# A change to a kernel

A Trainium2 kernel in Tile for eight cores. Each change is traced through the code before it is run; then its result is given, and at the end why.

## The inputs

From the reference program:

~~~python
D_MODEL = 1024
BATCH = 1
SEQ = 512
DEPTH = 1
CHUNK = 64
MEM_LEN = 256
NORM_EPS = 1e-6
GN_EPS = 1e-5
LRU_W = 512
LRU_BLOCKS = 8
LRU_BW = LRU_W // LRU_BLOCKS
CONV_W = 4
LRU_C = 8.0
CA_HEADS = 8
CA_HD = 64
CA_PREV = 8
CA_BAND = (CA_PREV + 1) * CHUNK
REL_CLIP = 128
RET_HEADS = 8
RET_HD = 64
RET_VD = 64
DIFF_HEADS = 4
DIFF_HD = 64
DIFF_VD = 2 * DIFF_HD
Q_BLOCK = 128
MX_HEADS = 4
MX_HD = 128
N_GROUPS = 4
EXP_PER_GROUP = 8
N_EXPERTS = N_GROUPS * EXP_PER_GROUP
TOP_K = 2
D_EXPERT = 512
MOE_BLOCK = 256
N_BRANCH = 4
BRANCH_W = 512
SPLIT_WIDTHS = (
    LRU_W, LRU_W,
    CA_HEADS * CA_HD, CA_HEADS * CA_HD, CA_HEADS * CA_HD,
    RET_HEADS * RET_HD, RET_HEADS * RET_HD, RET_HEADS * RET_VD, RET_HEADS * RET_VD,
    DIFF_HEADS * 2 * DIFF_HD, DIFF_HEADS * 2 * DIFF_HD, DIFF_HEADS * DIFF_VD,
    N_BRANCH * D_MODEL,
)
IN_COLS = sum(SPLIT_WIDTHS)
kernel_name = "hybrid_lru_chunkattn_retention_diffattn_hmoe"
~~~

The reference program's inputs, by name, type and shape, before any split over the cores:

~~~text
x: bfloat16 [1, 512, 1024]
mem: bfloat16 [1, 256, 1024]
norm_mix: bfloat16 [1, 1024]
w_in: bfloat16 [1, 1024, 10240]
conv_w: bfloat16 [1, 4, 512]
conv_b: bfloat16 [1, 512]
lru_wa: bfloat16 [1, 8, 64, 64]
lru_ba: bfloat16 [1, 512]
lru_wx: bfloat16 [1, 8, 64, 64]
lru_bx: bfloat16 [1, 512]
lru_lambda: bfloat16 [1, 512]
ca_rel_bias: bfloat16 [1, 8, 257]
diff_lambda: bfloat16 [1, 4, 64]
diff_subln: bfloat16 [1, 128]
w_branch: bfloat16 [1, 4, 512, 1024]
w_out: bfloat16 [1, 1024, 1024]
norm_mem: bfloat16 [1, 1024]
mem_norm: bfloat16 [1024]
w_mq: bfloat16 [1, 1024, 512]
w_mk: bfloat16 [1, 1024, 512]
w_mv: bfloat16 [1, 1024, 512]
w_mo: bfloat16 [1, 512, 1024]
norm_ffn: bfloat16 [1, 1024]
w_group: bfloat16 [1, 1024, 4]
b_group: bfloat16 [1, 4]
w_router: bfloat16 [1, 1024, 32]
b_router: bfloat16 [1, 32]
w1: bfloat16 [1, 32, 1024, 512]
w3: bfloat16 [1, 32, 1024, 512]
w2: bfloat16 [1, 32, 512, 1024]
final_norm: bfloat16 [1024]
~~~

## The kernel

This version passes the check below. Parts that the changes do not touch are left out, as marked.

~~~python
import numpy as np
import ml_dtypes
import concourse.bass as bass
from concourse import mybir
BF = mybir.dt.bfloat16
FH = mybir.dt.float16
F32 = mybir.dt.float32
U32 = mybir.dt.uint32
ALU = mybir.AluOpType
ACT = mybir.ActivationFunctionType
AX = mybir.AxisListType
ALLC = ("core_a", "core_b", "hbm")
GROUPS = [list(range(8))]
NEG = -1.0e30
CAP = 72
LOW = min(CAP, 64)
PAIR = 128
NXB = -(-(512 - LOW) // LOW)
def input_shard_spec():
    return {
        "conv_w": (None, None, ALLC),
        "conv_b": (None, ALLC),
# ... lines 23 to 56 left out
def kernel(tc, ins, outs):
    nc = tc.nc
    cb_d, dec_d, pc_d = _consts(nc)
    V, S, G, PE = nc.vector, nc.scalar, nc.gpsimd, nc.tensor
    mm = PE.matmul
    def stt(out, in0, scalar, in1, op0, op1, **kw):
        return V.scalar_tensor_tensor(out, in0, scalar, in1, op0, op1, **kw)
    with tc.sbuf_pool(name="base", bufs=1) as base, \
         tc.sbuf_pool(name="arena", bufs=1) as ar, \
         tc.psum_pool(name="ps", bufs=6) as pp:
        def ps(shape, dt=F32):
            return pp.tile(shape, dt, tag="ps", bufs=6, name="ps")
        def warm(n):
            pw = ps([128, 512])
            for _ in range(n):
                mm(pw[:], wz[:, 0:128], wz[:])
        def T(shape, dt, name):
            return base.tile(shape, dt, name=name)
        KB = 1024
        class Region:
            def __init__(self, start, size):
                self.start, self.end, self.cur = start, start + size, start
            def __call__(self, shape, dt, name, bufs=1, tag=None):
                n = int(np.prod(shape[1:])) * mybir.dt.size(dt)
                n = (n + 31) // 32 * 32
                o = self.cur
                self.cur += n * bufs
                assert self.cur <= self.end, (name, self.cur, self.end)
                return ar.tile(shape, dt, name=name, tag=tag or name, bufs=bufs, offset=o)
        RB = Region(0, 64 * KB)
# ... lines 87 to 92 left out
        ew = [None] * 4
        mo = None
        def load_expert(reg, e, a=None):
            a = a or reg([128, 8, 1024], BF, f"w13_{e}")
            c = reg([128, 4, 1024], BF, f"w2_{e}")
            nc.sync.dma_start(out=a[:, :, 0:512], in_=ins["w1"][0, e].rearrange("(k p) n -> p k n", p=128))
            nc.sync.dma_start(out=a[:, :, 512:1024], in_=ins["w3"][0, e].rearrange("(k p) n -> p k n", p=128))
            nc.sync.dma_start(out=c[:], in_=ins["w2"][0, e].rearrange("(k p) n -> p k n", p=128))
            ew[e] = (a, c)
        cb = T([128, 1152], BF, "cb")
        ident, jrev, abase = cb[:, 0:128], cb[:, 128:256], cb[:, 256:768]
# ... lines 104 to 118 left out
        id2 = T([128, 128], BF, "id2")
        wz = T([128, 512], FH, "wz")
        onesf = T([64, 128], F32, "onesf")
        junk = T([128, 2], F32, "junk")
        lg = T([128, 40], F32, "lg")
        thr = T([128, 16], F32, "thr")
        it32 = T([128, 96], F32, "it32")
        ith = T([128, 4, CAP], FH, "ith")
        sy = T([128, 8, 3, 64], FH, "sy")
        sg = T([128, 8, 4, 64], FH, "sg")
# ... lines 129 to 132 left out
        G_MEM, G_FFN, G_FIN = 0, 8, 16
        CB, CS = 64 * KB, 100 * KB
        if True:
            RX = Region(CB, 16 * KB)
            R1 = Region(CB + 16 * KB, CS - 16 * KB)
            RL = Region(CB, 16 * KB)
            Q = R1
            ET = mybir.EngineType
            mo = tc.manual_schedule(engines={ET.SP, ET.Activation, ET.DVE, ET.PE})
            mo.__enter__()
            ms = tc.manual_schedule(engines={ET.Pool})
            ms.__enter__()
            hi64 = slice(64, 128)
            xin = RX([128, 4, 1024], BF, "xin")
            for t in range(4):
# ... lines 148 to 154 left out
            nc.scalar.dma_start(out=pmix[:], in_=ins["norm_mix"][0].rearrange("(a b) -> a b", a=8))
            nc.scalar.dma_start(out=lamc[hi64], in_=ins["lru_lambda"][0].unsqueeze(1))
            for i, nm in enumerate(("conv_b", "lru_ba", "lru_bx")):
                nc.sync.dma_start(out=prow[29 + i:30 + i, 64:128], in_=ins[nm][:, :])
            nc.sync.dma_start(out=prow[25:29, 64:128], in_=ins["conv_w"][0])
            nc.sync.dma_start(out=cb[:, 128:1152], in_=cb_d[:, 128:1152])
            pid = nc.sync.partition_id()
            V.memset(wz[:], 0.0)
            V.memset(mh[:], -0.5)
            V.memset(onesf[:], 1.0)
            V.memset(junk[:], 1.0)
            for i in range(18):
                pw = ps([128, 512])
                mm(pw[:], wz[:, 0:128], wz[:])
            cq = Q([128, 512], FH, "cq")
            ck = Q([128, 512], FH, "ck")
# ... lines 171 to 188 left out
            G.dma_start(out=wlr[64:128, 1, 64:128], in_=ins["lru_wx"][0, 0])
            for i, nm in enumerate(("norm_mem", "norm_ffn")):
                G.dma_start(out=prow[8 * i:8 * i + 8, :], in_=ins[nm][0].rearrange("(a b) -> a b", a=8))
            G.dma_start(out=prow[16:24, :], in_=ins["final_norm"][:].rearrange("(a b) -> a b", a=8))
            G.dma_start(out=prow[24:25, :], in_=ins["diff_subln"][:, :])
            frd = nc.dram_tensor("frow_d", [640], BF)
            off = dict(ax=0, ag=512, bq=1024, bk=1536, bv=2048, cq=2560, ck=3072, cv=3584, cg=4096, dq=4608, dk=5120, dv=5632, g=6144)
            def wsl(start, n):
                return ins["w_in"][0, :, bass.ds(start, n)].rearrange("(k p) n -> p k n", p=128)
            brev = Q([128, 512], BF, "brev")
            w1t = Q([128, 8, 128], BF, "wi1")
# ... lines 200 to 204 left out
            def load2(wt, lo, hi):
                nc.sync.dma_start(out=wt[:, :, 0:64], in_=wsl(pid * 64 + off[lo], 64))
                nc.sync.dma_start(out=wt[:, :, 64:128], in_=wsl(pid * 64 + off[hi], 64))
            nc.sync.dma_start(out=pc[:], in_=pc_d[bass.ds(pid, 1)].rearrange("a p c -> (a p) c"))
            load2(w3t, "bq", "dq")
            load2(w4t, "bk", "dk")
# ... lines 211 to 216 left out
            def rstd_pow(out, ssum, n, eps):
                t = base.tile(list(ssum.shape), F32, tag="rsm", bufs=4, name="rsm")
                V.tensor_scalar(t[:], ssum, 1.0 / n, eps, ALU.mult, ALU.add)
                G.tensor_tensor(out, t[:], mh[0:ssum.shape[0], 0:ssum.shape[1]], ALU.pow)
# ... lines 221 to 223 left out
            for t in range(4):
                if t % 2 == 1:
                    S.activation(xn[:, t], xin[:, t], ACT.Square, accum_out=ssx[:, t:t + 1])
                else:
                    stt(xn[:, t], xin[:, t], 1.0, xin[:, t], ALU.mult, ALU.mult, accum_out=ssx[:, t:t + 1])
            V.tensor_copy(identh[:], ident)
            V.tensor_scalar(id2[:], ident, 2.0, None, ALU.mult)
            ptm = ps([128, 8], BF)
            PE.transpose(ptm[:], pmix[:], ident[0:8, 0:8])
            for h in range(2):
                rstd_pow(rx[:, 2 * h:2 * h + 2], ssx[:, 2 * h:2 * h + 2], 1024.0, 1e-6)
# ... lines 235 to 238 left out
            G.tensor_copy(frow[:, 0:384], rel[:, 256:257].to_broadcast([1, 384]))
            rev = bass.AP(tensor=rel[:].tensor, offset=rel[:, 256:257].offset, ap=[rel[:].ap[0], (-1, 257)])
            G.tensor_copy(frow[:, 383:640], rev)
            G.dma_start(out=frd[:].unsqueeze(0), in_=frow[:])
            mmem = Q([128, 8], BF, "mmem")
            G.dma_start(out=mmem[:], in_=ins["mem_norm"][:].rearrange("(p k) -> p k", k=8))
# ... lines 245 to 248 left out
            G.dma_start(out=wrt[:, :, 4:36], in_=ins["w_router"][0].rearrange("(k p) n -> p k n", p=128))
            nc.sync.dma_start(out=brev[:], in_=bass.AP(tensor=frd, offset=0, ap=[(1, 128), (1, 512)]))
            nc.sync.dma_start(out=wgt[:], in_=wsl(pid * 512 + off["g"], 512))
            dec = Q([128, 512], F32, "dec")
# ... lines 253 to 258 left out
            nc.sync.dma_start(out=wmv[:], in_=ins["w_mv"][0].rearrange("(p k) n -> p k n", k=8))
            nc.sync.dma_start(out=xmy[:], in_=ins["x"][0, bass.ds(pid * 64, 64), :])
            wb = ins["w_branch"][0]
            nc.sync.dma_start(out=wab[0:64], in_=wb[1].rearrange("(r p) n -> p r n", p=64))
# ... lines 263 to 270 left out
            for t in range(4):
                for k in range(8):
                    PE.transpose(pts[k // 2][:, k % 2, 128 * t:128 * t + 128], xn[:, t, 128 * k:128 * k + 128], identh[:])
            for k in range(8):
                if k in (2, 3, 6):
                    S.activation(hT[:, k], pts[k // 2][:, k % 2], ACT.Copy, scale=gmix[:, k:k + 1])
                else:
                    V.tensor_scalar(hT[:, k], pts[k // 2][:, k % 2], gmix[:, k:k + 1], None, ALU.mult)
            def proj(wt):
                p = ps([128, 512])
                for k in range(8):
                    mm(p[:], wt[:, k], hT[:, k], start=(k == 0), stop=(k == 7))
                return p
            islope = Q([128, 128], BF, "islope")
            dcw = Q([128, 4, 128], FH, "dcw")
            vv = Q([128, 4, 256], FH, "vv")
            def s8(ap):
                return ap.rearrange("p (s c) -> p s c", s=8)
            p = proj(w3t)
            S.mul(bq[0:64], p[0:64], 0.125)
            V.tensor_scalar(dq[hi64], p[hi64], 0.125, None, ALU.mult)
            V.tensor_scalar(islope[:], ident, pc[:, 0:1], None, ALU.mult)
            p = proj(w4t)
            S.copy(bdk[:], p[:])
            def params():
                pt = ps([128, 48], BF)
                PE.transpose(pt[:], prow[:], ident[0:48, 0:48])
                V.tensor_copy(prm[:], pt[:])
                V.tensor_scalar(lr[hi64, 6:8], prm[hi64, 30:32], 0.5, None, ALU.mult)
                for j in range(4):
                    V.tensor_scalar(dcw[:, j], ident, prm[:, 25 + j:26 + j], None, ALU.mult)
                V.tensor_scalar(sub8[:], prm[:, 24:25], 0.8, None, ALU.mult)
            nsp = lr[hi64, 5:6]
            sp_ = Q([128, 8], F32, "sp_")
            def lc(i):
                return sp_[hi64, i:i + 1]
            def f_sp0():
                stt(lc(0), lamc[hi64], -1.0, lamc[hi64], ALU.mult, ALU.min)
                S.activation(lc(1), lc(0), ACT.Exp)
                V.tensor_scalar(lr[hi64, 3:4], lamc[hi64], -1.0, 0.0, ALU.mult, ALU.max)
            def f_sp1():
                V.tensor_scalar(lc(2), lc(1), 2.0, None, ALU.add)
                V.reciprocal(lc(3), lc(2))
                stt(lc(4), lc(1), 2.0, lc(3), ALU.mult, ALU.mult)
                S.activation(lc(5), lc(4), ACT.Exp)
                V.tensor_scalar(lc(6), lc(1), 1.0, None, ALU.add)
            def f_sp2():
                V.tensor_tensor(lc(2), lc(6), lc(5), ALU.add)
                V.tensor_tensor(lc(0), lc(6), lc(5), ALU.subtract)
                V.reciprocal(lc(3), lc(2))
                V.tensor_tensor(lc(0), lc(0), lc(3), ALU.mult)
                stt(lc(4), lc(0), 2.0, lc(4), ALU.mult, ALU.add)
            def f_sp3():
                V.tensor_tensor(lr[hi64, 4:5], lc(4), lr[hi64, 3:4], ALU.add)
                V.tensor_scalar(nsp, lr[hi64, 4:5], -4.0, None, ALU.mult)
            def f_p1():
                p = proj(w1t)
                S.copy(xr[hi64, 3:515], p[hi64])
                V.tensor_copy(cq[0:64], p[0:64])
            cgt = Q([128, 4, 64], F32, "cgt")
            cgs = Q([128, 4, 64], F32, "cgs")
            def f_v(t):
                p = ps([128, 320])
                for k in range(8):
                    mm(p[:], hT[:, k, 128 * t:128 * t + 128], wvt[:, k], start=(k == 0), stop=(k == 7))
                if t % 2 == 0:
                    S.copy(vv[:, t], p[:, 0:256])
                else:
                    V.tensor_copy(vv[:, t], p[:, 0:256])
                S.activation(cgt[:, t], p[:, 256:320], ACT.Tanh, scale=0.5)
                stt(cgs[:, t], cgt[:, t], 1.0, p[:, 256:320], ALU.add, ALU.mult)
            def f_conv():
                p = ps([128, 512])
                for j in range(4):
                    mm(p[:], dcw[:, j], xr[:, j:j + 512], start=(j == 0), stop=(j == 3))
                S.activation(xc[hi64], p[hi64], ACT.Identity, bias=prm[hi64, 29:30])
# ... lines 347 to 351 left out
            def f_lru1():
                pr, pi = ps([128, 512]), ps([128, 512])
                mm(pr[:], wlr[:, 0], xc[:])
                mm(pi[:], wlr[:, 1], xc[:])
                S.activation(tr[hi64], pr[hi64], ACT.Tanh, bias=lr[hi64, 6:7], scale=0.5)
                S.activation(ti[hi64], pi[hi64], ACT.Tanh, bias=lr[hi64, 7:8], scale=0.5)
            def f_lru2():
                S.activation(av[hi64], tr[hi64], ACT.Exp, bias=nsp, scale=nsp)
                S.activation(tt_[hi64], tr[hi64], ACT.Tanh, bias=nsp, scale=nsp)
                S.activation(tr[hi64], av[hi64], ACT.Square)
                stt(cv[hi64], ti[hi64], 1.0, xc[hi64], ALU.add, ALU.mult)
            def f_lru3():
                stt(tt_[hi64], tr[hi64], 1.0, tt_[hi64], ALU.add, ALU.mult)
            def f_lru4():
                S.activation(tr[hi64], tt_[hi64], ACT.Sqrt, scale=-0.25)
            def f_lru5():
                V.tensor_tensor(cv2[hi64], cv[hi64], tr[hi64], ALU.mult)
            def f_lru6():
                V.tensor_tensor_scan(hs[hi64], av[hi64], cv2[hi64], 0.0, ALU.mult, ALU.add)
            def f_lru7():
                stt(sy[hi64, :, 0, :], s8(hs[hi64]), 0.5, s8(g1[hi64]), ALU.mult, ALU.mult)
            def f_p2():
                p = proj(w2t)
                V.tensor_copy(xg[hi64], p[hi64])
                S.mul(ck[0:64], p[0:64], 0.125)
                G.tensor_tensor(g1[hi64], xg[hi64], xg[hi64], ALU.mult)
                G.tensor_scalar(g2[hi64], g1[hi64], 0.044715, 1.0, ALU.mult, ALU.add)
                G.tensor_tensor(g1[hi64], g2[hi64], xg[hi64], ALU.mult)
            def f_gelu():
                S.activation(g2[hi64], g1[hi64], ACT.Tanh, scale=0.7978845608028654)
            def f_gelu2():
                stt(g1[hi64], g2[hi64], 1.0, xg[hi64], ALU.add, ALU.mult)
            def f_gate(j):
                p = ps([128, 512])
                for k in range(8):
                    mm(p[:], wgt[:, k, 128 * j:128 * j + 128], hT[:, k], start=(k == 0), stop=(k == 7))
                S.activation(sg[:, :, j, :], s8(p[:]), ACT.Tanh, scale=0.5)
# ... lines 389 to 394 left out
            def A1(n):
                w, i = tiles[n]
                nk = 128 * (i + 1)
                if i == 3:
                    pos[w] = pp.tile([128, 512], F32, tag="ac", bufs=2, name="ac")
                qt, bl, br = (bq, jrev, brev[:]) if w == 0 else (dq, islope[:], abase)
                sp = ps([128, 512])
                mm(sp[:, 0:nk], qt[:, 128 * i:128 * i + 128], bdk[:, 0:nk], start=True, stop=False)
                mm(sp[:, 0:nk], bl, br[:, 512 - nk:512], start=False, stop=True)
                V.tensor_reduce(sts[n][:, 0:1], sp[:, 0:nk], axis=AX.X, op=ALU.max, negate=True)
                S.activation(pes[n % 3][:, 0:nk], sp[:, 0:nk], ACT.Exp, bias=sts[n][:, 0:1], accum_out=sts[n][:, 1:2])
            def A2(n):
                nk = 128 * (tiles[n][1] + 1)
                V.reciprocal(sts[n][:, 2:3], sts[n][:, 1:2])
                V.tensor_scalar(pns[n % 3][:, 0:nk], pes[n % 3][:, 0:nk], sts[n][:, 2:3], None, ALU.mult)
            def B(n):
                w, i = tiles[n]
                nk = 128 * (i + 1)
                ptp = ps([128, 512], FH)
                for kb in range(i + 1):
                    PE.transpose(ptp[:, 128 * kb:128 * kb + 128], pns[n % 3][:, 128 * kb:128 * kb + 128], identh[:])
                if n in (0, 4, 5, 6):
                    S.copy(pTs[n % 3][:, 0:nk], ptp[:, 0:nk])
                else:
                    V.tensor_copy(pTs[n % 3][:, 0:nk], ptp[:, 0:nk])
            def C(n):
                w, i = tiles[n]
                for kb in range(i + 1):
                    lv = vv[:, kb, 0:128] if w == 0 else vv[:, kb, 128:256]
                    mm(pos[w][:, 128 * i:128 * i + 128], lv, pTs[n % 3][:, 128 * kb:128 * kb + 128], start=(kb == 0), stop=(kb == i))
                if i == 0:
                    if w == 0:
                        S.copy(sy[0:64, :, 0, :], s8(pos[w][0:64]))
                    else:
                        S.copy(sy[:, :, 2, :], s8(pos[w][:]))
            sd = Q([128, 4, 512], FH, "sd")
            dtab = dec
            on0 = Q([128, 4, 64], F32, "on0")
            on = Q([128, 4, 2, 64], FH, "on")
            def f_ret1(kb):
                nq = 512 - 128 * kb
                sp = ps([128, 512])
                mm(sp[:, 0:nq], ck[:, 128 * kb:128 * kb + 128], cq[:, 128 * kb:512])
                V.tensor_tensor(sd[:, kb, 0:nq], sp[:, 0:nq], dtab[:, 0:nq], ALU.mult)
            def f_ret2():
# ... lines 440 to 452 left out
                G.tensor_tensor(rc[:], rct[:], mh[:, 0:4], ALU.pow)
                return po, ba, rc
            def f_ret2b(po, ba, rc):
                nmr = Q([128, 4], F32, "nmr")
                stt(nmr[:], ba[:, :, 0], -1.0, rc[:], ALU.mult, ALU.mult)
                for i in range(4):
                    S.activation(on0[:, i], po[:, i], ACT.Identity, bias=nmr[:, i:i + 1], scale=rc[:, i:i + 1])
            def f_ret2c():
                for d in range(2):
                    stt(on[:, :, d], on0[:], 0.5, cgs[:], ALU.mult, ALU.mult)
            def f_ret3():
                ptp = ps([128, 512], FH)
                for i in range(4):
                    PE.transpose(ptp[:, 128 * i:128 * i + 128], on[:, i].rearrange("p a b -> p (a b)"), identh[:])
                V.tensor_copy(sy[:, :, 1, :], s8(ptp[:]))
            msm = Q([128, 2], F32, "msm")
# ... lines 469 to 471 left out
            def f_mem1():
                S.activation(mT[:].rearrange("p a b -> p (a b)"), memt[:], ACT.Square, accum_out=msm[:, 0:1])
                rstd_pow(msm[:, 1:2], msm[:, 0:1], 1024.0, 1e-6)
                V.tensor_copy(mmf[:], mmem[:])
            def f_mem2a():
                V.tensor_scalar(memn, memt[:], msm[:, 1:2], None, ALU.mult)
            def f_mem2b():
                for kh in range(2):
                    pt = ps([128, 4, 128], FH)
                    for k4 in range(4):
                        PE.transpose(pt[:, k4], memn.rearrange("p (c k) -> p k c", k=8)[:, 4 * kh + k4], identh[:])
                    V.tensor_tensor(mT[:, 4 * kh:4 * kh + 4], pt[:], mmf[:, 4 * kh:4 * kh + 4].unsqueeze(2).to_broadcast([128, 4, 128]), ALU.mult)
            def f_mem3():
                pk = ps([128, 2, 128])
                for k in range(8):
                    mm(pk[:, 0], wmk[:, k], mT[:, k], start=(k == 0), stop=(k == 7))
                for k in range(8):
                    mm(pk[:, 1], mT[:, k], wmv[:, k], start=(k == 0), stop=(k == 7))
                S.copy(skv[:].rearrange("p (a b) -> p a b", a=2), pk[:])
            def f_x():
                pt = ps([128, 8, 64], BF)
                for k in range(8):
                    PE.transpose(pt[:, k], xmy[:, 128 * k:128 * k + 128], ident[0:64, 0:64])
                S.copy(xT[:], pt[:])
            dl = Q([128, 8], F32, "dl")
            dlt = Q([128, 64], F32, "dlt")
            def f_dlam1():
                for i in range(2):
                    stt(dlt[:], dlam[:, 2 * i], 1.0, dlam[:, 2 * i + 1], ALU.mult, ALU.mult, accum_out=dl[:, i:i + 1])
                S.activation(dl[:, 2:4], dl[:, 0:2], ACT.Exp)
            def f_dlam2():
                V.tensor_sub(dl[:, 4:5], dl[:, 3:4], dl[:, 2:3])
                V.tensor_scalar(nlam[:], dl[:, 4:5], 0.2, None, ALU.subtract)
# ... lines 505 to 526 left out
        with tc.collective(replica_groups=GROUPS, shared_outs=[ry[:], rg[:], rkv[:]], sems=3) as cc:
            s1, s2, s3 = cc.sems
            cc.remote_dma_broadcast_einops(ry[:], sy[:], remote_sem=s3, rearrange="R p S j c -> S p R j c")
            f_gate(3)
            S.copy(wmo[0:1, 0, 0:1], ident[0:1, 0:1])
            V.memset(lg[:], NEG)
            G.iota(thr[:], pattern=[[LOW, 16]], base=0, channel_multiplier=0, allow_small_or_imprecise_dtypes=True)
            G.iota(it32[:], pattern=[[1, 96]], base=0, channel_multiplier=0, allow_small_or_imprecise_dtypes=True)
            for e in range(4):
                V.tensor_scalar(ith[:, e], it32[:, 0:CAP], -1.0 if e % 2 else 1.0, float(CAP) if e % 2 else 1.0, ALU.mult, ALU.add)
            wmqh = wmq[:].bitcast(FH)
            for k in range(8):
# ... lines 539 to 544 left out
            RE = Region(CB, 16 * KB)
            E2 = Region(CB + 40 * KB, 24 * KB)
            R2 = Region(CB + 64 * KB, 27 * KB)
            Q = RE
            load_expert(Region(CB + 16 * KB, 24 * KB), 1)
            E3 = Region(0, 24 * KB)
            def fl(t):
                return t[:].rearrange("p a b -> p (a b)")
            def gk(b):
                return rg[:, 2 * b:2 * b + 2].rearrange("p r j c -> p (r j c)")
            ryv = ry[:].rearrange("p (h m) j c -> p h m j c", m=2)
            od = Q([128, 4, 64], F32, "od")
# ... lines 557 to 564 left out
            def ab(d):
                ds_ = slice(128 * d, 128 * d + 128)
                for r in range(8):
                    mm(pb[:, d], wab[0:64, r, ds_], ry[0:64, r, 0, :], start=(r == 0), stop=(r == 7))
                    mm(pa[:, d], wab[hi64, r, ds_], ry[hi64, r, 0, :], start=(r == 0), stop=(r == 7))
# ... lines 570 to 580 left out
            rd = Q([64, 4, 64], F32, "rd")
            V.tensor_tensor(rd[:], ident[0:64, 0:64].unsqueeze(1).to_broadcast([64, 4, 64]), sv[:].unsqueeze(2).to_broadcast([64, 4, 64]), ALU.mult)
        if True:
            prd = ps([128, 256])
# ... lines 585 to 592 left out
            po = [pp.tile([128, 4, 64], F32, tag="ac", bufs=2, name="ac") for _ in range(2)]
# ... lines 594 to 604 left out
            Q = R2
# ... lines 606 to 608 left out
            for d in range(8):
                pz = po[d // 4][:, d % 4]
                mm(pz, id2[:], xT[:, d], start=True, stop=False)
                for k in range(8):
                    mm(pz, wout[:, k, 128 * d:128 * d + 128], mg[:, k], start=False, stop=(k == 7))
            S.mul(x1h[:, 0:4], po[0][:], 0.5)
            V.tensor_scalar(x1h[:, 4:8], po[1][:], 0.5, None, ALU.mult)
# ... lines 616 to 619 left out
            def gain(col):
                return prm[:, col:col + 8].unsqueeze(2).to_broadcast([128, 8, 64])
            def norm_sums(sq):
                pn_ = ps([128, 1])
                for hh in range(2):
                    for d in range(8):
                        mm(pn_[64 * hh:64 * hh + 64, :], sq[:, d], ones[:, 0:1], start=(d == 0), stop=(d == 7))
                return pn_
            pq = ps([128, 4, 64])
            for h in range(4):
# ... lines 630 to 642 left out
            px = [pp.tile([128, 4, 64], F32, tag="ac", bufs=2, name="ac") for _ in range(2)]
# ... lines 644 to 650 left out
            for hh in range(2):
                V.reciprocal(sm[:, 6 + hh:7 + hh], sm[:, 4 + hh:5 + hh])
                V.tensor_scalar(pmn[:, hh], pm[:, hh], sm[:, 6 + hh:7 + hh], None, ALU.mult)
                for mb in range(2):
                    PE.transpose(ptm[:, 2 * hh + mb], pmn[:, hh, 128 * mb:128 * mb + 128], identh[:])
            S.copy(pmT[:, 0:2], ptm[:, 0:2])
            V.tensor_copy(pmT[:, 2:4], ptm[:, 2:4])
            pom = ps([128, 4, 64])
# ... lines 659 to 661 left out
            om = Q([128, 4, 64], FH, "om")
            S.copy(om[:], pom[:])
            x2 = Q([128, 8, 64], F32, "x2")
            xh = Q([128, 8, 64], FH, "xh")
# ... lines 666 to 668 left out
            for d in range(8):
                pz = px[d // 4][:, d % 4]
                mm(pz, identh[:], x1h[:, d], start=True, stop=False)
                mm(pz, identh[:], x1l[:, d], start=False, stop=False)
                for k in range(4):
                    mm(pz, wmo[:, k, 128 * d:128 * d + 128], om[:, k], start=False, stop=(k == 3))
            def gainh(col, hh):
                return prm[:, col + 4 * hh:col + 4 * hh + 4].unsqueeze(2).to_broadcast([128, 4, 64])
            for hh in range(2):
                h4 = slice(4 * hh, 4 * hh + 4)
                S.copy(x2[:, h4], px[hh][:])
                S.activation(sq2[:, h4], x2[:, h4], ACT.Square)
                V.tensor_tensor(xh[:, h4], x2[:, h4], gainh(G_FFN, hh), ALU.mult)
            for hh in range(2):
                h4 = slice(4 * hh, 4 * hh + 4)
                V.tensor_tensor(xg2[:, h4], x2[:, h4], gainh(G_FFN, hh), ALU.mult)
                if hh == 0:
# ... lines 686 to 688 left out
            for d in range(8):
                PE.transpose(ptt[64 * (d // 4):64 * (d // 4) + 64, d % 4], xh[:, d], identh[:])
            r2 = Q([128, 1], F32, "n2r")
            rstd_pow(r2[:], pn2[:], 1024.0, 1e-6)
# ... lines 693 to 696 left out
            for hh in range(2):
                for d in range(8):
                    mm(plg[64 * hh:64 * hh + 64], xh[:, d], wrt[:, d], start=(d == 0), stop=False)
                for d in range(8):
                    mm(plg[64 * hh:64 * hh + 64], xl[:, d], wrt[:, d], start=False, stop=(d == 7))
            rT = Q([128, 8, 512], FH, "rT")
            rW = Q([128, 8, 4], F32, "rW")
            rM = Q([128, 8, 4], BF, "rM")
# ... lines 705 to 718 left out
            el = Q([128, 4, 8], F32, "el")
            V.tensor_tensor(el[:], lg[:, 8:40].rearrange("p (g e) -> p g e", g=4), ngm[:].unsqueeze(2).to_broadcast([128, 4, 8]), ALU.add)
            em = Q([128, 8], F32, "em")
            ei = Q([128, 8], U32, "ei")
            elf = el[:].rearrange("p g e -> p (g e)")
            V.max(em[:], elf)
            V.max_index(ei[:], em[:], elf)
            wv = Q([128, 6], F32, "wv")
            V.tensor_sub(wv[:, 0:1], em[:, 1:2], em[:, 0:1])
            S.activation(wv[:, 1:2], wv[:, 0:1], ACT.Exp)
            S.activation(junk[:, 0:1], junk[:, 1:2], ACT.Silu)
            eif = Q([128, 2], F32, "eif")
            V.tensor_copy(eif[:], ei[:, 0:2])
            sM = Q([128, 32], BF, "sM")
            sM1 = Q([128, 32], F32, "sM1")
            V.tensor_scalar(sM1[:], it32[:, 0:32], eif[:, 0:1], None, ALU.is_equal)
            stt(sM[:], it32[:, 0:32], eif[:, 1:2], sM1[:], ALU.is_equal, ALU.add)
            stt(wv[:, 2:3], wv[:, 1:2], 1.0, ng[:, 1:2], ALU.add, ALU.mult)
            V.reciprocal(wv[:, 3:4], wv[:, 2:3])
            V.tensor_tensor(wv[:, 4:5], wv[:, 3:4], wv[:, 1:2], ALU.mult)
            sW = Q([128, 32], F32, "sW")
            sW1 = Q([128, 32], F32, "sW1")
            V.tensor_scalar(sW1[:], it32[:, 0:32], eif[:, 0:1], wv[:, 3:4], ALU.is_equal, ALU.mult)
            V.tensor_scalar(sW[:], it32[:, 0:32], eif[:, 1:2], wv[:, 4:5], ALU.is_equal, ALU.mult)
            V.tensor_add(sW[:], sW[:], sW1[:])
            w13_2 = E2([128, 8, 1024], BF, "w13_2")
            V.tensor_copy(w13_2[0:1, 0, 0:1], sW[0:1, 0:1])
            load_expert(E2, 2, w13_2)
            load_expert(E3, 3)
            warm(10)
            with tc.collective(replica_groups=GROUPS, shared_outs=[rT[:], rM[:], rW[:]], sems=3) as cc:
                s1, s2, s3 = cc.sems
                cc.remote_dma_broadcast_einops(rT[:], tS[:], remote_sem=s1, repeat="R p f -> S p R f")
                cc.remote_dma_broadcast_einops(rM[:], sM[:].rearrange("p (s g) -> p s g", s=8), remote_sem=s2, rearrange="R p S g -> S p R g")
                cc.remote_dma_broadcast_einops(rW[:], sW[:].rearrange("p (s g) -> p s g", s=8), remote_sem=s3, rearrange="R p S g -> S p R g")
                cc.wait_inc(s2, 16, acquire=[rM[:]])
                cc.wait_inc(s1, 16, acquire=[rT[:]])
                cc.wait_inc(s3, 16, acquire=[rW[:]])
            Q = Region(24 * KB, 32 * KB)
            R3 = Region(CB + 16 * KB, 24 * KB)
            R4 = Region(CB + 40 * KB, 24 * KB)
            ovf = Region(56 * KB, 8 * KB)([128, 8, 8, 64], FH, "ovf")
            for d in range(8):
                S.copy(ovf[:, d].rearrange("p s c -> p (s c)"), wz[:])
            msk = rM
            pcnt = ps([128, 4])
            for r in range(8):
                mm(pcnt[:], blk, msk[:, r], start=(r == 0), stop=(r == 7))
            ppos = ps([128, 8, 4])
            mm(ppos[:], tri, msk[:], start=True, stop=False)
            for r in range(7):
                mm(ppos[:, r + 1:8], blk, msk[:, r].unsqueeze(1).to_broadcast([128, 7 - r, 4]), start=False, stop=(r == 6))
            slot = Q([128, 8, 4], FH, "slot")
            smn = Q([128, 8, 4], FH, "smn")
            cnt = Q([128, 2, 2], F32, "cnt")
            lim = Q([128, 2, 2], F32, "lim")
            oh = Q([128, 8, 4, CAP], FH, "oh")
            xe = Q([128, 8, 4 * CAP], FH, "xe")
            def onehot(o, it, sl, r, rows=slice(0, 128)):
                V.tensor_tensor(o[rows, r], it[rows], sl[rows, r].unsqueeze(2).to_broadcast([rows.stop - rows.start, 4, CAP]), ALU.is_equal)
            V.tensor_copy(cnt[:], pcnt[:].rearrange("p (a b) -> p a b", a=2))
            stt(slot[:], ppos[:], 1.0, msk[:], ALU.add, ALU.mult)
            onehot(oh, ith, slot, 0)
            psum2 = Q([128, 2], F32, "psum2")
            V.tensor_tensor(psum2[:], cnt[:, :, 0], cnt[:, :, 1], ALU.add)
            V.tensor_scalar(psum2[:], psum2[:], float(PAIR), float(LOW - CAP), ALU.is_gt, ALU.mult)
            V.tensor_scalar(lim[:], psum2[:].unsqueeze(2).to_broadcast([128, 2, 2]), float(CAP), None, ALU.add)
            limv = lim[:].rearrange("p a b -> p (a b)")
            V.tensor_tensor(smn[:], slot[:], limv.unsqueeze(1).to_broadcast([128, 8, 4]), ALU.is_le)
            V.tensor_tensor(smn[:], smn[:], slot[:], ALU.mult)
            acc = [ps([128, 4 * CAP]) for _ in range(6)] + [pp.tile([128, 4 * CAP], F32, tag="ac", bufs=2, name="ac") for _ in range(2)]
            def gmm(d, r):
                mm(acc[2 * d][:], rT[0:64, r, 128 * d:128 * d + 128], oh[0:64, r].rearrange("p e c -> p (e c)"), start=(r == 0), stop=(r == 7))
                mm(acc[2 * d + 1][:], rT[hi64, r, 128 * d:128 * d + 128], oh[hi64, r].rearrange("p e c -> p (e c)"), start=(r == 0), stop=(r == 7))
            for r in range(8):
                if r > 0:
                    onehot(oh, ith, smn, r)
                for d in (3, 0, 1):
                    gmm(d, r)
            cex = Q([128, 4], F32, "cex")
# ... lines 799 to 807 left out
            V.tensor_copy(nxi[:], nxf[:])
            V.tensor_copy(rWh[:], rW[:])
            for d in (3, 0, 1):
                S.copy(xe[:, d], acc[2 * d][:])
                V.tensor_copy(xe[:, 4 + d], acc[2 * d + 1][:])
            for r in range(8):
                gmm(2, r)
            S.copy(xe[:, 2], acc[4][:])
            V.tensor_copy(xe[:, 6], acc[5][:])
            nx = nc.values_load(nxi[0:1, 0:1], min_val=0, max_val=NXB)
            ot = Q([128, 2, 512], FH, "ot")
            ye = Q([128, 2, 1024], FH, "ye")
            sls = Q([128, 8, CAP], F32, "sls")
            hds = [Q([128, 4, 128], FH, f"hd{i}") for i in range(4)]
            ohw = Q([64, 8, 2, 128], FH, "ohw")
            oht = Q([64, 8, 2, CAP], FH, "oht")
            for e in range(4):
                pad = slice(0, 128 - CAP) if e % 2 else slice(CAP, 128)
                S.copy(hds[e][:, :, pad], wz[:, 0:4 * (128 - CAP)].rearrange("p (f c) -> p f c", f=4))
            def hslot(e):
                return hds[e][:, :, 128 - CAP:128] if e % 2 else hds[e][:, :, 0:CAP]
            def f_ohw(o):
                ov_ = o[0:64].rearrange("p r (q z) c -> p r q z c", z=2)
                wv_ = rWh[0:64].rearrange("p r (q z) -> p r q z", z=2)
                def wb_(z):
                    return wv_[:, :, :, z].unsqueeze(3).to_broadcast([64, 8, 2, CAP])
                G.memset(ohw[:, :, :, CAP:128], 0.0)
                G.tensor_tensor(ohw[:, :, :, 0:CAP], ov_[:, :, :, 0], wb_(0), ALU.mult)
                G.tensor_tensor(oht[:], ov_[:, :, :, 1], wb_(1), ALU.mult)
                od_ = ohw[:, :, :, 128 - CAP:128]
                G.tensor_tensor(od_, od_, oht[:], ALU.add)
            def f_ot(q):
                pt = ps([128, 512], FH)
                for r in range(8):
                    PE.transpose(pt[:, 64 * r:64 * r + 64], ohw[:, r, q], identh[0:64, 0:64])
                S.copy(ot[:, q], pt[:])
            def f_hu(e):
                w13 = ew[e][0]
                ph_, pu = ps([128, 4, CAP]), ps([128, 4, CAP])
                cs = slice(e * CAP, e * CAP + CAP)
                for z, pz in ((0, ph_), (512, pu)):
                    for f in range(4):
                        for k in (3, 7, 0, 4, 1, 5, 2, 6):
                            mm(pz[:, f], w13[:, k, z + 128 * f:z + 128 * f + 128], xe[:, k, cs], start=(k == 3), stop=(k == 6))
                sl = sls[:, 4 * (e % 2):4 * (e % 2) + 4]
                S.activation(sl, ph_[:], ACT.Silu)
                V.tensor_tensor(hslot(e), sl, pu[:], ALU.mult)
            def f_w2(q):
                for n in range(2):
                    py = ps([128, 512])
                    for e in (2 * q, 2 * q + 1):
                        for f in range(4):
                            mm(py[:], hds[e][:, f], ew[e][1][:, f, 512 * n:512 * n + 512], start=(e % 2 == 0 and f == 0), stop=(e % 2 == 1 and f == 3))
                    if n == 0:
                        S.copy(ye[:, q, 0:512], py[:])
                    else:
                        V.tensor_copy(ye[:, q, 512:1024], py[:])
            RV = Region(CB, 16 * KB)
            oha = RV([128, 8, 4, CAP], FH, "oha")
            ohb = RV([128, 8, 4, CAP], FH, "ohb")
            xe2 = RV([128, 8, 4 * CAP], FH, "xe2")
            itx = RV([128, 4, CAP], FH, "itx")
            mo.__exit__(None, None, None)
            with tc.If(nx > 0):
                V.tensor_scalar(itx[:], ith[:], float(LOW), 1000.0, ALU.is_gt, ALU.mult)
                V.tensor_tensor(itx[:], itx[:], ith[:], ALU.add)
                V.tensor_tensor(slot[:], slot[:], limv.unsqueeze(1).to_broadcast([128, 8, 4]), ALU.subtract)
                V.memset(oha[hi64], 0.0)
                V.memset(ohb[0:64], 0.0)
                with tc.For_i(0, nx, 1):
                    for r in range(8):
                        onehot(oha, itx, slot, r, slice(0, 64))
                        onehot(ohb, itx, slot, r, hi64)
                    V.tensor_scalar(slot[:], slot[:], float(LOW), None, ALU.subtract)
                    f_ohw(oha)
                    with tc.For_i(0, 4, 1) as d:
                        a0, a1 = ps([128, 4 * CAP]), ps([128, 4 * CAP])
                        for o_, a_ in ((oha, a0), (ohb, a1)):
                            for r in range(8):
                                mm(a_[:], rT[:, r, bass.ds(d * 128, 128)], o_[:, r].rearrange("p e c -> p (e c)"), start=(r == 0), stop=(r == 7))
                        S.copy(xe2[:, bass.ds(d, 1)], a0[:].unsqueeze(1))
                        V.tensor_copy(xe2[:, bass.ds(d + 4, 1)], a1[:].unsqueeze(1))
                    for e in range(4):
                        cs = slice(e * CAP, e * CAP + CAP)
                        with tc.For_i(0, 8, 1) as z:
                            pz = ps([128, CAP])
                            for k in range(8):
                                mm(pz[:], ew[e][0][:, k, bass.ds(z * 128, 128)], xe2[:, k, cs], start=(k == 0), stop=(k == 7))
                            V.tensor_copy(sls[:, bass.ds(z, 1)], pz[:].unsqueeze(1))
                        S.activation(sls[:, 0:4], sls[:, 0:4], ACT.Silu)
                        V.tensor_tensor(hslot(e), sls[:, 0:4], sls[:, 4:8], ALU.mult)
                    for q in range(2):
                        f_ot(q)
                        with tc.For_i(0, 2, 1) as n:
                            py = ps([128, 512])
                            for e in (2 * q, 2 * q + 1):
                                for f in range(4):
                                    mm(py[:], hds[e][:, f], ew[e][1][:, f, bass.ds(n * 512, 512)], start=(e % 2 == 0 and f == 0), stop=(e % 2 == 1 and f == 3))
                            S.copy(ye[:, q, bass.ds(n * 512, 512)], py[:])
                    with tc.For_i(0, 8, 1) as d:
                        p = ps([128, 512])
                        for q in range(2):
                            mm(p[:], ye[:, q, bass.ds(d * 128, 128)], ot[:, q], start=(q == 0), stop=(q == 1))
                        od_ = ovf[:, bass.ds(d, 1)].rearrange("p d s c -> p (d s c)")
                        V.tensor_tensor(od_, p[:], od_, ALU.add)
            mo = tc.manual_schedule(engines={ET.SP, ET.Activation, ET.DVE, ET.PE})
            mo.__enter__()
            f_ohw(oh)
            f_hu(0)
            f_hu(1)
            f_hu(2)
            f_w2(0)
            f_hu(3)
            f_ot(0)
            f_ot(1)
            f_w2(1)
            R6 = Region(0, 24 * KB)
            szs = [R6([128, 8, 4, 64], FH, f"sz{i}") for i in range(2)]
            rzs = [R3([128, 8, 4, 64], FH, f"rz{i}") for i in range(2)]
            x3s = [R3([128, 4, 64], F32, f"x3{i}") for i in range(2)]
            sq3s = [R3([128, 4, 64], BF, f"sq3{i}") for i in range(2)]
            xfs = [R3([128, 4, 64], FH, f"xf{i}") for i in range(2)]
            fSs = [R3([128, 256], FH, f"fS{i}") for i in range(2)]
            r3 = R3([128, 1], F32, "n3r")
            rFs = [R4([128, 8, 256], FH, f"rF{i}") for i in range(2)]
            rR = R4([128, 8, 1], F32, "rR")
            oF = R4([128, 8, 512], BF, "oF")
            parts = [(0, 1, 4, 5), (2, 3, 6, 7)]
            def hqj(ap, q):
                return ap.rearrange("p (h q j) c -> p h q j c", h=2, q=2)[:, :, q]
            with tc.collective(replica_groups=GROUPS, shared_outs=[rzs[0][:], rzs[1][:], rFs[0][:], rFs[1][:], rR[:]], sems=5) as cc:
                for q in range(2):
                    for i, d in enumerate(parts[q]):
                        p = ps([128, 512])
                        for e in range(2):
                            mm(p[:], ye[:, e, 128 * d:128 * d + 128], ot[:, e], start=(e == 0), stop=(e == 1))
                        V.tensor_tensor(szs[q][:, :, i, :], p[:].rearrange("p (s c) -> p s c", s=8), ovf[:, d], ALU.add)
                    cc.remote_dma_broadcast_einops(rzs[q][:], szs[q][:], remote_sem=cc.sems[q], rearrange="R p S d c -> S p R d c")
                for q in range(2):
                    cc.wait_inc(cc.sems[q], 16, acquire=[rzs[q][:]])
                    p = ps([128, 256])
                    for r in range(8):
                        mm(p[:], identh[:], rzs[q][:, r].rearrange("p d c -> p (d c)"), start=(r == 0), stop=(r == 7))
                    V.tensor_tensor(x3s[q][:].rearrange("p (h j) c -> p h j c", h=2), p[:].rearrange("p (h j c) -> p h j c", h=2, j=2), hqj(x2[:], q), ALU.add)
                    V.tensor_tensor(xfs[q][:].rearrange("p (h j) c -> p h j c", h=2), x3s[q][:].rearrange("p (h j) c -> p h j c", h=2),
                                    prm[:, G_FIN:G_FIN + 8].rearrange("p (h q j) -> p h q j", h=2, q=2)[:, :, q].unsqueeze(3).to_broadcast([128, 2, 2, 64]), ALU.mult)
                    S.activation(sq3s[q][:], x3s[q][:], ACT.Square)
                    ptf = ps([128, 2, 128], FH)
                    for j in range(2):
                        for h in range(2):
                            PE.transpose(ptf[64 * h:64 * h + 64, j], xfs[q][:, 2 * h + j], identh[:])
                    V.tensor_copy(fSs[q][:], ptf[:].rearrange("p a b -> p (a b)"))
                    cc.remote_dma_broadcast_einops(rFs[q][:], fSs[q][:], remote_sem=cc.sems[2 + q], repeat="R p f -> S p R f")
                pn3 = ps([128, 1])
                for hh in range(2):
                    for q in range(2):
                        for i in range(4):
                            mm(pn3[64 * hh:64 * hh + 64, :], sq3s[q][:, i], ones[:, 0:1], start=(q == 0 and i == 0), stop=(q == 1 and i == 3))
                rstd_pow(r3[:], pn3[:], 1024.0, 1e-6)
                cc.remote_dma_broadcast_einops(rR[:], r3[:], remote_sem=cc.sems[4], repeat="R p f -> S p R f")
                cc.wait_inc(cc.sems[2], 16, acquire=[rFs[0][:]])
                cc.wait_inc(cc.sems[3], 16, acquire=[rFs[1][:]])
                cc.wait_inc(cc.sems[4], 16, acquire=[rR[:]])
            ov = outs[0][0].rearrange("(r p) (h f) -> h p r f", p=64, h=2)
            k = 0
            for r0, r1 in ((0, 2), (2, 4), (4, 8)):
                for r in range(r0, r1):
                    for q in range(2):
                        o = oF[:, r, 256 * q:256 * q + 256]
                        if k % 3 == 2:
                            S.activation(o, rFs[q][:, r], ACT.Copy, scale=rR[:, r])
                        else:
                            V.tensor_scalar(o, rFs[q][:, r], rR[:, r], None, ALU.mult)
                        k += 1
                for h in range(2):
                    nc.sync.dma_start(out=ov[h, :, r0:r1], in_=oF[64 * h:64 * h + 64, r0:r1])
        mo.__exit__(None, None, None)
~~~

## The check

Each version is built for the chip and then run in the instruction-level simulator with its race detector on. The run must end, and the outputs must be finite and agree with the reference within bounds. A version can fail by a data race, a semaphore race, a deadlock, NaN or inf, wrong values, a read of memory that it has not written, or a refusal by the build. The simulator fills memory that was never written with NaN and refuses most reads of bytes that still belong to an earlier tile. Tile gives a tile its slot at its first write; tiles of one tag take their slots in the order in which the code first writes them, while other ready work may be reordered; a deadlock over slots is found when the kernel is built.

## Change 1, to the kernel above

~~~diff
--- before.py
+++ after.py
@@ -758,8 +758,6 @@
             R3 = Region(CB + 16 * KB, 24 * KB)
             R4 = Region(CB + 40 * KB, 24 * KB)
             ovf = Region(56 * KB, 8 * KB)([128, 8, 8, 64], FH, "ovf")
-            for d in range(8):
-                S.copy(ovf[:, d].rearrange("p s c -> p (s c)"), wz[:])
             msk = rM
             pcnt = ps([128, 4])
             for r in range(8):
@@ -841,7 +839,7 @@
                 for r in range(8):
                     PE.transpose(pt[:, 64 * r:64 * r + 64], ohw[:, r, q], identh[0:64, 0:64])
                 S.copy(ot[:, q], pt[:])
-            def f_hu(e):
+            def f_hu(e, xe):
                 w13 = ew[e][0]
                 ph_, pu = ps([128, 4, CAP]), ps([128, 4, CAP])
                 cs = slice(e * CAP, e * CAP + CAP)
@@ -862,67 +860,68 @@
                         S.copy(ye[:, q, 0:512], py[:])
                     else:
                         V.tensor_copy(ye[:, q, 512:1024], py[:])
+            parts = [(0, 1, 4, 5), (2, 3, 6, 7)]
+            def f_experts(oh, xe):
+                f_ohw(oh)
+                f_hu(0, xe)
+                f_hu(1, xe)
+                f_hu(2, xe)
+                f_w2(0)
+                f_hu(3, xe)
+                f_ot(0)
+                f_ot(1)
+                f_w2(1)
+            def f_comb(d):
+                p = ps([128, 512])
+                for q in range(2):
+                    mm(p[:], ye[:, q, 128 * d:128 * d + 128], ot[:, q], start=(q == 0), stop=(q == 1))
+                return p
+            def sched():
+                return tc.manual_schedule(engines={ET.SP, ET.Activation, ET.DVE, ET.PE})
             RV = Region(CB, 16 * KB)
-            oha = RV([128, 8, 4, CAP], FH, "oha")
-            ohb = RV([128, 8, 4, CAP], FH, "ohb")
+            oh2 = RV([128, 8, 4, CAP], FH, "oh2")
             xe2 = RV([128, 8, 4 * CAP], FH, "xe2")
             itx = RV([128, 4, CAP], FH, "itx")
+            szs = [RV([128, 8, 4, 64], FH, "sz0"), Region(CB + 64 * KB, 4 * KB)([128, 8, 4, 64], FH, "sz1")]
             mo.__exit__(None, None, None)
-            with tc.If(nx > 0):
+            with tc.If(nx > 0, preferred_fallthrough_block=False) as cond:
+                for d in range(8):
+                    S.copy(ovf[:, d].rearrange("p s c -> p (s c)"), wz[:])
                 V.tensor_scalar(itx[:], ith[:], float(LOW), 1000.0, ALU.is_gt, ALU.mult)
                 V.tensor_tensor(itx[:], itx[:], ith[:], ALU.add)
                 V.tensor_tensor(slot[:], slot[:], limv.unsqueeze(1).to_broadcast([128, 8, 4]), ALU.subtract)
-                V.memset(oha[hi64], 0.0)
-                V.memset(ohb[0:64], 0.0)
                 with tc.For_i(0, nx, 1):
                     for r in range(8):
-                        onehot(oha, itx, slot, r, slice(0, 64))
-                        onehot(ohb, itx, slot, r, hi64)
+                        onehot(oh2, itx, slot, r)
                     V.tensor_scalar(slot[:], slot[:], float(LOW), None, ALU.subtract)
-                    f_ohw(oha)
-                    with tc.For_i(0, 4, 1) as d:
+                    for d in range(4):
                         a0, a1 = ps([128, 4 * CAP]), ps([128, 4 * CAP])
-                        for o_, a_ in ((oha, a0), (ohb, a1)):
-                            for r in range(8):
-                                mm(a_[:], rT[:, r, bass.ds(d * 128, 128)], o_[:, r].rearrange("p e c -> p (e c)"), start=(r == 0), stop=(r == 7))
-                        S.copy(xe2[:, bass.ds(d, 1)], a0[:].unsqueeze(1))
-                        V.tensor_copy(xe2[:, bass.ds(d + 4, 1)], a1[:].unsqueeze(1))
-                    for e in range(4):
-                        cs = slice(e * CAP, e * CAP + CAP)
-                        with tc.For_i(0, 8, 1) as z:
-                            pz = ps([128, CAP])
-                            for k in range(8):
-                                mm(pz[:], ew[e][0][:, k, bass.ds(z * 128, 128)], xe2[:, k, cs], start=(k == 0), stop=(k == 7))
-                            V.tensor_copy(sls[:, bass.ds(z, 1)], pz[:].unsqueeze(1))
-                        S.activation(sls[:, 0:4], sls[:, 0:4], ACT.Silu)
-                        V.tensor_tensor(hslot(e), sls[:, 0:4], sls[:, 4:8], ALU.mult)
+                        for r in range(8):
+                            mm(a0[:], rT[0:64, r, 128 * d:128 * d + 128], oh2[0:64, r].rearrange("p e c -> p (e c)"), start=(r == 0), stop=(r == 7))
+                            mm(a1[:], rT[hi64, r, 128 * d:128 * d + 128], oh2[hi64, r].rearrange("p e c -> p (e c)"), start=(r == 0), stop=(r == 7))
+                        S.copy(xe2[:, d], a0[:])
+                        V.tensor_copy(xe2[:, 4 + d], a1[:])
+                    f_experts(oh2, xe2)
+                    for d in range(8):
+                        p = f_comb(d)
+                        V.tensor_tensor(ovf[:, d], p[:].rearrange("p (s c) -> p s c", s=8), ovf[:, d], ALU.add)
+                with sched():
+                    f_experts(oh, xe)
                     for q in range(2):
-                        f_ot(q)
-                        with tc.For_i(0, 2, 1) as n:
-                            py = ps([128, 512])
-                            for e in (2 * q, 2 * q + 1):
-                                for f in range(4):
-                                    mm(py[:], hds[e][:, f], ew[e][1][:, f, bass.ds(n * 512, 512)], start=(e % 2 == 0 and f == 0), stop=(e % 2 == 1 and f == 3))
-                            S.copy(ye[:, q, bass.ds(n * 512, 512)], py[:])
-                    with tc.For_i(0, 8, 1) as d:
-                        p = ps([128, 512])
-                        for q in range(2):
-                            mm(p[:], ye[:, q, bass.ds(d * 128, 128)], ot[:, q], start=(q == 0), stop=(q == 1))
-                        od_ = ovf[:, bass.ds(d, 1)].rearrange("p d s c -> p (d s c)")
-                        V.tensor_tensor(od_, p[:], od_, ALU.add)
-            mo = tc.manual_schedule(engines={ET.SP, ET.Activation, ET.DVE, ET.PE})
+                        for i, d in enumerate(parts[q]):
+                            V.tensor_tensor(szs[q][:, :, i, :], f_comb(d)[:].rearrange("p (s c) -> p s c", s=8), ovf[:, d], ALU.add)
+            with cond.Else():
+                with sched():
+                    f_experts(oh, xe)
+                    for q in range(2):
+                        for i, d in enumerate(parts[q]):
+                            pv = f_comb(d)[:].rearrange("p (s c) -> p s c", s=8)
+                            if i % 2 == 0:
+                                V.tensor_copy(szs[q][:, :, i, :], pv)
+                            else:
+                                S.copy(szs[q][:, :, i, :], pv)
+            mo = sched()
             mo.__enter__()
-            f_ohw(oh)
-            f_hu(0)
-            f_hu(1)
-            f_hu(2)
-            f_w2(0)
-            f_hu(3)
-            f_ot(0)
-            f_ot(1)
-            f_w2(1)
-            R6 = Region(0, 24 * KB)
-            szs = [R6([128, 8, 4, 64], FH, f"sz{i}") for i in range(2)]
             rzs = [R3([128, 8, 4, 64], FH, f"rz{i}") for i in range(2)]
             x3s = [R3([128, 4, 64], F32, f"x3{i}") for i in range(2)]
             sq3s = [R3([128, 4, 64], BF, f"sq3{i}") for i in range(2)]
@@ -932,16 +931,10 @@
             rFs = [R4([128, 8, 256], FH, f"rF{i}") for i in range(2)]
             rR = R4([128, 8, 1], F32, "rR")
             oF = R4([128, 8, 512], BF, "oF")
-            parts = [(0, 1, 4, 5), (2, 3, 6, 7)]
             def hqj(ap, q):
                 return ap.rearrange("p (h q j) c -> p h q j c", h=2, q=2)[:, :, q]
             with tc.collective(replica_groups=GROUPS, shared_outs=[rzs[0][:], rzs[1][:], rFs[0][:], rFs[1][:], rR[:]], sems=5) as cc:
                 for q in range(2):
-                    for i, d in enumerate(parts[q]):
-                        p = ps([128, 512])
-                        for e in range(2):
-                            mm(p[:], ye[:, e, 128 * d:128 * d + 128], ot[:, e], start=(e == 0), stop=(e == 1))
-                        V.tensor_tensor(szs[q][:, :, i, :], p[:].rearrange("p (s c) -> p s c", s=8), ovf[:, d], ALU.add)
                     cc.remote_dma_broadcast_einops(rzs[q][:], szs[q][:], remote_sem=cc.sems[q], rearrange="R p S d c -> S p R d c")
                 for q in range(2):
                     cc.wait_inc(cc.sems[q], 16, acquire=[rzs[q][:]])
~~~

### Trace

1. The hunks in order.
   - The eight `S.copy(ovf[:, d]..., wz[:])` lines leave the main path.
   - `f_hu` takes `xe` as an argument.
   - `parts`, `f_experts`, `f_comb` and `sched` are new.
   - `RV` now holds `oh2`, `xe2`, `itx` and `sz0`. `sz1` lies at `CB + 64 * KB`. `oha` and `ohb` go.
   - `tc.If` gains `preferred_fallthrough_block=False` and an `Else`. The zeroing of `ovf` moves into the If.
   - The dynamic inner loops of the overflow loop are unrolled, with contractions over half the rows for `a0` and `a1`. It accumulates in `ovf`.
   - The main expert pass and the combine are written in both branches.
   - `R6`, the old `szs` and the combine in the collective go. The broadcasts of `szs` stay.

2. Zeroing of `ovf`. Does any path read it unwritten? The readers are the loop's `V.tensor_tensor(ovf[:, d], p..., ovf[:, d], ALU.add)` and, after the loop, `V.tensor_tensor(szs[q][:, :, i, :], ..., ovf[:, d], ALU.add)`. Both stand inside the If, after the copies for d = 0..7, each of 8×64 = 512 elements from `wz` [128, 512]. The Else never names `ovf`. Closed by the branch itself.

3. Space in `RV`, in bytes per partition.
   - `oh2`: 8·4·72·2 = 4608, so 0 to 4608.
   - `xe2`: 8·288·2 = 4608, to 9216.
   - `itx`: 4·72·2 = 576, to 9792.
   - `sz0`: 8·4·64·2 = 4096, to 13888.

   The limit is 16384, and each size is a multiple of 32. `sz1` is 4096 in a region of exactly 4 KiB, so its assert holds with equality. The region from `CB` earlier held the `RX`, `RL` and `RE` tiles. The printed `RE` ones (`od`, `rd`) are last used long before, and the passing code already reused these bytes as `RV`.

4. `sz1` at `CB + 64 KB`. It overlays the first 4096 bytes of `R2`. Is a live tile there? `x2` is read after the broadcast (`hqj(x2[:], q)`), so an overlap with it would be fatal. `Q = R2` comes before lines 606 to 608, which are left out, so the exact offset cannot be formed. What the printed uses show comes before `x2`:
   - `x1h`, 8·64 fp16, 1024;
   - `x1l`, 1024 if of the same kind;
   - `pm` over 2×256, at least 1024;
   - `pmn`, transposed against fp16 `identh`, 1024;
   - `pmT`, at least 512;
   - `om`, 512.

   These come to at least 5120 if all were allocated from `R2`. That would put `x2` past 4096, and the bytes under `sz1` would be tiles of the merge and memory-attention part, finished before the routing. Their declarations are unseen, so this place stays open but leans safe.

5. Half-row one-hots. Before, `oha` had rows 64 to 127 zeroed and `ohb` rows 0 to 63, with 128-row matmuls. Now `onehot(oh2, itx, slot, r)` writes all 128 rows for r = 0..7, and `mm(a0[:], rT[0:64, ...], oh2[0:64, ...])` and `mm(a1[:], rT[hi64, ...], oh2[hi64, ...])` contract 64 rows each. The dropped rows contributed zero, so the sums are equal. Both operands start at the same partition, 0 or 64. The output is 288 fp32 = 1152 bytes, within one bank. For d = 0, `xe2[:, 0]` and `xe2[:, 4]` are written; for d = 3, `xe2[:, 3]` and `xe2[:, 7]`. All eight planes are covered.

6. Do the interleaved a0 and a1 groups disturb each other? The Trainium skill's PSUM page warns that different row tiles must not write one bank at once and that a start flag clears a whole bank's bits. `a0` and `a1` are separate `ps` tiles, live together, and so in separate banks. `gmm` has the same form with its own `acc` tiles. Separate tiles close this.

7. The loop carried by hand, first trip: `slot` has had `limv` subtracted, the one-hots match it, and then `slot` drops by 64. Entries of `itx` above 64 are raised by 1000 and match nothing, as before. `f_experts(oh2, xe2)` writes `ohw`, `ot`, `hds` and `ye`, and `f_comb(d)` for d = 0..7 adds into `ovf`. A middle trip repeats this with `slot` 64 lower. On the last, trip nx, `ovf` holds the total, formerly built by the dynamic inner loops. Reuse of `ye` and `ot` between trips is ordered by Tile's dependencies and the back-edge barrier.

8. Does the main pass after the loop see spoilt inputs? `f_experts(oh, xe)` reads `oh` and `xe`, which the overflow writes nowhere; it writes `oh2` and `xe2`. The pads of `hds` were set before the branch, and `hslot` leaves them alone. `ohw` gets its pad memset and its sums again in each `f_ohw`. The order, overflow first and main second, is the old one.

9. The Else. Each f_comb value is copied to `szs[q][:, :, i, :]` for i = 0..3, by V for even i and by S for odd i. The four slices fill each tile. V and S read different PSUM tiles; a collision would need the same bank. Output is fp16 in SBUF from an fp32 PSUM input, and adding zero was equivalent. In the If, each add has one PSUM input and one SBUF input, which is legal. For q = 1 the planes d are 2, 3, 6, 7, the order the later `hqj` expects.

10. PSUM slots under manual order. Tag `ps` has 6 buffers. `f_hu(0)` to `f_hu(2)` take two each, read by S and V immediately in program order. `f_w2(0)` takes a slot freed by `f_hu(0)`. `f_ot` waits on Pool's `ohw`, which depends on `oh` and `rWh`, and takes a `ps` slot as well. Each `f_comb` is consumed before the following one needs its slot. No consumer stands behind its own producer, so no cycle appears.

11. Tiles first written in a branch and read after it. `szs` is written in both branches and read by the broadcast after them. `ye` and `ot` in the passing code were already first written inside the If and read afterwards. The second write in the Else is new, but Tile has `cmp.Else()` directly following its If, and that is the form here. `manual_schedule` inside a branch, and the keyword `preferred_fallthrough_block`, are not described; a refusal there cannot be shown.

12. Collective. `rzs` stand in `R3`, over expert 1's weights, and `rFs` in `R4`, over expert 2's. Both are last read inside the branches. `shared_outs` keeps the ready signal behind the release of those bytes. Both broadcasts now issue after the branch, with the same semaphores `cc.sems[0]` and `cc.sems[1]` and the same waits at 16. No semaphore line changed, and no collective sits inside the branch, so cores with different `nx` may take different sides.

13. Weighing. No printed line gives a certain fault. The riskiest access is the write of `sz1` over the start of `R2`, whose layout is partly left out; the sizes before `x2` make it probably dead memory. Next is the new If/Else with manual scheduling in each branch. The values agree: half-row sums equal the zero-padded ones, and `ovf` is initialised wherever it is read. The forecast is a pass, with slot trouble at build time as the main alternative.

Verdict before the run: it passes the check (chance of passing: 75 in 100).

### Result

The version passed the check.

## Why change 1 passed

A near version deadlocked:

~~~text
concourse.bass_interp.DeadlockException: Deadlock detected!
Tile sz0_1604 (needed by I-2432, InstTensorTensor from kernel.py::913) is waiting for a slot of tag 'sz0' (without tag= or offset=, a tile's tag is its name) of pool 'arena' (bufs=1); live tiles on the bytes of that tag's free slots: w13_3_1420.
Tile ps_2453 (needed by I-2454, InstMatmult from kernel.py::879) is waiting for a slot of tag 'ps' (without tag= or offset=, a tile's tag is its name) of pool 'ps' (bufs=6); all of that tag's slots are held by ps_2429, ps_2433, ps_2437, ps_2441, ps_2445, ps_2449.
If the tiles on a line above must be live at the same time, raise bufs= for their tag or give some of them another tag.
[cut]
~~~

From that version to this one:

~~~diff
--- before.py
+++ after.py
@@ -861,6 +861,4 @@
                     else:
                         V.tensor_copy(ye[:, q, 512:1024], py[:])
-            R6 = Region(0, 24 * KB)
-            szs = [R6([128, 8, 4, 64], FH, f"sz{i}") for i in range(2)]
             parts = [(0, 1, 4, 5), (2, 3, 6, 7)]
             def f_experts(oh, xe):
@@ -885,4 +883,5 @@
             xe2 = RV([128, 8, 4 * CAP], FH, "xe2")
             itx = RV([128, 4, CAP], FH, "itx")
+            szs = [RV([128, 8, 4, 64], FH, "sz0"), Region(CB + 64 * KB, 4 * KB)([128, 8, 4, 64], FH, "sz1")]
             mo.__exit__(None, None, None)
             with tc.If(nx > 0, preferred_fallthrough_block=False) as cond:
~~~

The place most easily broken is where `szs` lives. Its tiles are now first written by the combine inside the If/Else arms, before the broadcasts that follow. In the near version they came from `R6 = Region(0, 24 * KB)`, the same bytes as `E3 = Region(0, 24 * KB)`, which holds expert 3's weights. The message says so: `sz0_1604`, wanted by a TensorTensor, waits for the slot while `w13_3_1420` is live on those bytes. Both arms call `f_experts`, whose `f_hu(3, xe)` reads `ew[3]`. Likely the weights cannot be released between the expert pass and the combine of one arm, because the other arm still reads them; the message names the live tile, not the reason. The `ps` line looks like a consequence: six slots held by tiles whose reader cannot issue.

The line that keeps this version right is `szs = [RV([128, 8, 4, 64], FH, "sz0"), Region(CB + 64 * KB, 4 * KB)([128, 8, 4, 64], FH, "sz1")]`. `RV` ends at 4608 + 4608 + 576 + 4096 = 13888 of 16384 bytes, clear of w13_3; `sz1` lies at the start of `R2`'s bytes, and the passing build shows that no tile live there blocks it. The deciding rule, that a tile waits until live tiles leave its bytes, comes from the message.

On a chip. No chip run of this version is shown, and a pass in the simulator leaves that open.

The trace in hindsight. The forecast was right, but the trace did not see the main risk. Step 4 tested `sz1` for a live tile, and step 3 checked `sz0` against older `RE` tiles; neither asked why `szs` had to leave the bytes of expert 3's weights, which both arms read. Step 10 found "no cycle appears" from the `ps` order alone, a conclusion that holds only because `szs` does not wait on such bytes. Steps 4 and 11 rested on left-out lines or on undescribed builder behaviour; the pass settles that `sz1` is free and that the keyword and the scheduling inside arms are accepted. The recounts 4608, 576, 4096 and 13888 hold. Step 1 is wrong to call `parts` new: the diff only moves it. Step 10's "No consumer stands behind its own producer" is worded the wrong way round, since every reader comes after its writer; what must not happen is a write that waits for a slot whose reader is queued behind that write. Step 11's precedent is weak, because the old code wrote `ye` and `ot` again after the If before it read them there.

To carry over. When a tile's first write moves into If/Else arms, check that its bytes do not overlap a tile that either arm still reads, since that tile may not be released in time within an arm.
